# A change to a kernel

A Trainium2 kernel in raw Bass for eight cores. Each change is traced through the code before it is run; then its result is given, and at the end why.

## The inputs

From the reference program:

~~~python
D_MODEL = 1024
BATCH = 8
SEQ = 2048
DEPTH = 1
MLA_HEADS = D_MODEL // 128
QK_NOPE_DIM = 64
QK_ROPE_DIM = 32
V_HEAD_DIM = 64
Q_LORA_RANK = 3 * D_MODEL // 8
KV_LORA_RANK = D_MODEL // 4
MLA_WIDTH = MLA_HEADS * V_HEAD_DIM
CONV_CHANNELS = D_MODEL - MLA_WIDTH
CONV_WIDTH = 31
ROPE_THETA = 10000.0
Q_BLOCK = 128
N_EXPERTS = 16
CAPACITY_FACTOR = 2
D_FF_EXPERT = 2 * D_MODEL
IN_COLS = Q_LORA_RANK + KV_LORA_RANK + QK_ROPE_DIM + 2 * CONV_CHANNELS
DEEPNORM_ALPHA = (2.0 * DEPTH) ** 0.25
DEEPNORM_BETA = (8.0 * DEPTH) ** -0.25
LN_EPS = 1e-5
RMS_EPS = 1e-6
def setup_inputs(seed: int = 0) -> dict:
    key = jax.random.key(seed)
    ks = jax.random.split(key, 24)
    f32 = jnp.float32
    L = DEPTH
    def nrm(k, shape, scale):
        return jax.random.normal(k, shape, f32) * scale
    def gain(k, shape):
        return 1.0 + 0.02 * jax.random.normal(k, shape, f32)
    x = jax.random.normal(ks[0], (BATCH, SEQ, D_MODEL), f32)
    offsets = jax.random.randint(ks[1], (BATCH, 1), 0, 64, dtype=jnp.int32)
    positions = jnp.arange(SEQ, dtype=jnp.int32)[None, :] + offsets
    return {
        "x": x,
        "positions": positions,
        "emb_ln_g": gain(ks[2], (D_MODEL,)),
        "emb_ln_b": nrm(ks[3], (D_MODEL,), 0.02),
        "w_in": nrm(ks[4], (L, D_MODEL, IN_COLS), D_MODEL ** -0.5),
        "q_norm_g": gain(ks[5], (L, Q_LORA_RANK)),
        "w_qb": nrm(ks[6], (L, Q_LORA_RANK, MLA_HEADS * (QK_NOPE_DIM + QK_ROPE_DIM)), Q_LORA_RANK ** -0.5),
        "kv_norm_g": gain(ks[7], (L, KV_LORA_RANK)),
        "w_kvb": nrm(ks[8], (L, KV_LORA_RANK, MLA_HEADS * (QK_NOPE_DIM + V_HEAD_DIM)), KV_LORA_RANK ** -0.5),
        "conv_w": nrm(ks[9], (L, CONV_WIDTH, CONV_CHANNELS), CONV_WIDTH ** -0.5),
        "conv_b": nrm(ks[10], (L, CONV_CHANNELS), 0.02),
        "conv_ln_g": gain(ks[11], (L, CONV_CHANNELS)),
        "conv_ln_b": nrm(ks[12], (L, CONV_CHANNELS), 0.02),
        "w_o": nrm(ks[13], (L, MLA_WIDTH + CONV_CHANNELS, D_MODEL), D_MODEL ** -0.5 * DEEPNORM_BETA),
        "ln1_g": gain(ks[14], (L, D_MODEL)),
        "ln1_b": nrm(ks[15], (L, D_MODEL), 0.02),
        "w_router": nrm(ks[16], (L, D_MODEL, N_EXPERTS), D_MODEL ** -0.5),
        "w_gate": nrm(ks[17], (L, N_EXPERTS, D_MODEL, D_FF_EXPERT), D_MODEL ** -0.5),
        "w_up": nrm(ks[18], (L, N_EXPERTS, D_MODEL, D_FF_EXPERT), D_MODEL ** -0.5),
        "w_down": nrm(ks[19], (L, N_EXPERTS, D_FF_EXPERT, D_MODEL), D_FF_EXPERT ** -0.5 * DEEPNORM_BETA),
        "ln2_g": gain(ks[20], (L, D_MODEL)),
        "ln2_b": nrm(ks[21], (L, D_MODEL), 0.02),
    }
~~~

## The kernel

This version passes the check below. Parts that the changes do not touch are left out, as marked.

~~~python
import contextlib
import numpy as np
import ml_dtypes
import concourse.bass as bass
import concourse.mybir as mybir
from concourse.bass_utils import run_bass_kernel_spmd
F32 = mybir.dt.float32
BF16 = mybir.dt.bfloat16
I32 = mybir.dt.int32
AF = mybir.ActivationFunctionType
ALU = mybir.AluOpType
AX = mybir.AxisListType
S = 2048
D = 1024
NT = 16
H = 8
E = 16
CAP = 256
FF = 2048
ALPHA = float(2.0 ** 0.25)
LN_EPS = 1e-5
RMS_EPS = 1e-6
SCALE = float(96.0 ** -0.5)
PI = float(np.pi)
TWO_PI = float(2.0 * np.pi)
NBIS = 28
FG = 512
NCH = FF // FG
FPC = FG // 128
NWB = 5
PRE = [c for c in range(7, E * NCH) if c % 3 == 1]
class Arena:
    LO = 16512
    HI = 229344
    def __init__(self, nc):
        self.nc = nc
        self.free = [(self.LO, self.HI)]
        self.pending = []
        self.n = 0
        self.live = {}
    def alloc(self, name, shape, dtype, top=False):
        esz = 2 if dtype == BF16 else 4
        nbytes = esz
        for d_ in shape[1:]:
            nbytes *= d_
        nbytes = (nbytes + 63) // 64 * 64
        order = list(enumerate(self.free))
        for i, (lo, hi) in order[::-1] if top else order:
            if hi - lo >= nbytes:
                if top:
                    self.free[i] = (lo, hi - nbytes)
                    lo = hi - nbytes
                else:
                    self.free[i] = (lo + nbytes, hi)
                self.n += 1
                t = self.nc.alloc_sbuf_tensor_at("%s_%d" % (name, self.n), list(shape), dtype, offset=lo)
                self.live[id(t)] = (lo, lo + nbytes)
                return t
        raise RuntimeError("SBUF arena out of memory for %s (%d bytes) free=%s" % (name, nbytes, self.free))
# ... lines 60 to 65 stand in the diff
        out = []
        for lo, hi in segs:
            if lo == hi:
                continue
            if out and out[-1][1] == lo:
                out[-1] = (out[-1][0], hi)
            else:
                out.append((lo, hi))
        self.free = out
def build():
    nc = bass.Bass("TRN2", target_bir_lowering=False)
    ar = Arena(nc)
    st = contextlib.ExitStack()
    def sem(name):
        return st.enter_context(nc.semaphore(name))
    def din(name, shape, dtype=F32):
        return nc.dram_tensor(name, list(shape), dtype, kind="ExternalInput").ap()
    x_d = din("x", [S, D])
    pos_d = din("pos", [128, 512], I32)
    g0pk_d = din("emb_ln_g_pk", [128, 8])
    b0pk_d = din("emb_ln_b_pk", [128, 8])
    g0_d = din("emb_ln_g", [128, D])
    b0_d = din("emb_ln_b", [128, D])
    w_in_d = din("w_in", [D, 1696])
    qg_d = din("q_norm_g", [128, 3])
    wqb_d = din("w_qb", [384, 768])
    kvg_d = din("kv_norm_g", [128, 2])
    wkvb_d = din("w_kvb", [256, 1024])
    cw_d = din("conv_w", [128, 4 * 31])
    cb_d = din("conv_b", [128, 4])
    clg_d = din("conv_ln_g", [128, 4])
    clb_d = din("conv_ln_b", [128, 4])
    wo_d = din("w_o", [D, D])
    g1_d = din("ln1_g", [128, D])
    b1_d = din("ln1_b", [128, D])
    wr_d = din("w_router", [D, E])
    g1pk_d = din("ln1_g_pk", [128, 8])
    b1pk_d = din("ln1_b_pk", [128, 8])
    wgu_d = din("w_gu", [E * NCH, 128, 16 * FG])
    wd_d = din("w_down", [E * NCH, 128, FPC * D])
    g2_d = din("ln2_g", [128, D])
    b2_d = din("ln2_b", [128, D])
    c_identf_d = din("c_identf", [128, 128])
    c_identb_d = din("c_identb", [128, 128], BF16)
    c_iota_d = din("c_iota", [128, 256])
    c_ustr_d = din("c_ustr", [128, 128], BF16)
    c_invf_d = din("c_invf", [128, 1])
    c_tp_d = din("c_tp", [128, NT * 2], BF16)
    c_gmat_d = din("c_gmat", [128, 128])
    out_d = nc.dram_tensor("out", [S, D], F32, kind="ExternalOutput").ap()
    macc = nc.dram_tensor("moe_acc", [S, D], F32).ap()
    wgu_s = nc.dram_tensor("w_gu_bf16", [len(PRE), 128, 16 * FG], BF16).ap()
    wd_s = nc.dram_tensor("w_down_bf16", [len(PRE), 128, FPC * D], BF16).ap()
    psum = nc.alloc_psum_tensor("ps", [128, 4096], F32)
    psum_b = psum.bitcast(BF16)
    pst = [psum[:, i * 1024:(i + 1) * 1024] for i in range(4)]
    def bank(i):
        return psum[:, i * 512:(i + 1) * 512]
    def bankb(i):
        return psum_b[:, i * 1024:(i + 1) * 1024]
    def gate(e, ends):
        for s_, v_ in ends:
            e.wait_ge(s_, v_)
    def ln_tiles(nm, nrot):
        return [dict(st=ar.alloc(nm + "st", [128, 2, 6], F32), mv=ar.alloc(nm + "mv", [128, 2], F32), sd=ar.alloc(nm + "sd", [128, 1], F32),
                     rs=ar.alloc(nm + "rs", [128, 1], F32), nm=ar.alloc(nm + "nm", [128, 1], F32)) for _ in range(nrot)]
    def ln_free(lst):
        for d_ in lst:
            ar.release(d_["st"], d_["mv"], d_["sd"], d_["rs"], d_["nm"])
# ... lines 135 to 144 left out
    epsln = ar.alloc("epsln", [128, 1], F32)
# ... lines 146 to 165 left out
    sig = [ar.alloc("sig", [128, 512], F32) for _ in range(2)]
# ... lines 167 to 172 left out
    rsc = [ar.alloc("rsc", [128, 512], F32) for _ in range(2)]
    NR1 = 8
    NHB = 4
    xta = [ar.alloc("xt", [128, D], F32) for _ in range(NR1)]
    hb = [ar.alloc("hb", [128, D], BF16) for _ in range(NHB)]
    stA = [ar.alloc("stA", [128, 2, 6], F32) for _ in range(2)]
# ... lines 179 to 185 left out
    def cast_chunks(e, lo, hi):
        for i in range(lo, hi):
# ... lines 188 to 196 left out
    ld_row = [sem("ld_row%d" % i) for i in range(NR1)]
    def row_loads(passes, p):
        return 16 * sum(len(range(p, NT, ring)) for ring in passes if p < ring)
# ... lines 200 to 203 left out
    dve_dg = sem("dve_Dg")
# ... lines 205 to 219 left out
    def sp_s0(e):
# ... lines 221 to 230 left out
        for t in range(4, NR1):
            e.dma_start(out=xta[t][:], in_=x_d[t * 128:(t + 1) * 128, :]).then_inc(ld_xa[t], 16)
        for t in range(NR1, NR1 + 4):
            p = t % NR1
            e.wait_ge(dve_hb, t - NR1 + 1)
# ... lines 236 to 241 left out
        for t in range(NR1 + 4, NT):
            p = t % NR1
            e.wait_ge(dve_hb, t - NR1 + 1)
# ... lines 245 to 257 left out
    def pool_s0(e):
        e.memset(epsln[:], LN_EPS).then_inc(pool_c, 1)
# ... lines 260 to 266 left out
        e.wait_ge(ld_xa[(NT - 1) % NR1], 16 * ((NT - 1) // NR1 + 1))
# ... lines 268 to 274 left out
    def dve_s0(e):
        def stats(t):
            p = t % NR1
            e.wait_ge(ld_xa[p], 16 * (t // NR1 + 1))
            if t >= 2:
                e.wait_ge(dve_ag, t - 1)
            e.bn_stats(out=stA[t % 2][:, 0, :], in_=xta[p][:, 0:512])
            e.bn_stats(out=stA[t % 2][:, 1, :], in_=xta[p][:, 512:1024]).then_inc(dve_st, 1)
            e.wait_ge(dve_st, t + 1)
            e.bn_aggr(out=mvA[:, t, :], in_=stA[t % 2][:]).then_inc(dve_ag, 1)
        def apply(b):
# ... lines 286 to 288 left out
            for t in range(4 * b, 4 * b + 4):
                if t >= NHB:
                    e.wait_ge(pe_tr, t - NHB + 1)
                e.tensor_scalar(out=hb[t % NHB][:], in0=xta[t % NR1][:], scalar1=rsA[:, t:t + 1], scalar2=nmA[:, t:t + 1], op0=ALU.mult, op1=ALU.add).then_inc(dve_hb, 1)
        def glu(it):
            b, m = divmod(it, 4)
            e.wait_ge(act_sig, it + 1)
            e.tensor_tensor(out=hcp[:, m, 15 + b * 512:15 + (b + 1) * 512], in0=bank((it % 2) * 2), in1=sig[it % 2][:], op=ALU.mult).then_inc(dve_hcp, 1)
        def diag(m):
            e.tensor_tensor(out=Dg[:, m * 31:(m + 1) * 31, :], in0=identb[:].unsqueeze(1).to_broadcast([128, 31, 128]),
                            in1=cw[:, m * 31:(m + 1) * 31].unsqueeze(2).to_broadcast([128, 31, 128]), op=ALU.mult).then_inc(dve_dg, 1)
# ... lines 300 to 311 left out
        for i, shift in enumerate((0.0, PI / 2.0)):
            n = 2 + 10 * i
            e.wait_ge(dve_rr, n)
            e.tensor_scalar(out=rt0[:], in0=ang[:], scalar1=shift, scalar2=1.0 / TWO_PI, op0=ALU.add, op1=ALU.mult).then_inc(dve_rr, 1)
# ... lines 316 to 321 left out
            e.tensor_scalar(out=rt1[:], in0=ang[:], scalar1=shift, scalar2=None, op0=ALU.add).then_inc(dve_rr, 1)
            e.wait_ge(dve_rr, n + 4)
            e.scalar_tensor_tensor(out=rt1[:], in0=rt0[:], scalar=-TWO_PI, in1=rt1[:], op0=ALU.mult, op1=ALU.add).then_inc(dve_rr, 1)
# ... lines 325 to 327 left out
            e.scalar_tensor_tensor(out=rt1[:], in0=rt0[:], scalar=-TWO_PI, in1=rt1[:], op0=ALU.mult, op1=ALU.add).then_inc(dve_rr, 1)
# ... lines 329 to 331 left out
            e.scalar_tensor_tensor(out=rt1[:], in0=rt0[:], scalar=TWO_PI, in1=rt1[:], op0=ALU.mult, op1=ALU.add).then_inc(dve_rr, 1)
# ... lines 333 to 349 left out
    def act_s0(e):
        def rstd(b):
            e.wait_ge(dve_ag, 4 * b + 4)
            e.activation(out=sdA[:, 4 * b:4 * b + 4], in_=mvA[:, 4 * b:4 * b + 4, 1], func=AF.Ln, bias=epsln[:], scale=1.0).then_inc(act_ln, 1)
            e.wait_ge(act_ln, b + 1)
            e.activation(out=rsA[:, 4 * b:4 * b + 4], in_=sdA[:, 4 * b:4 * b + 4], func=AF.Exp, scale=-0.5).then_inc(act_rs, 1)
        def evac(b):
            e.wait_ge(pe_tr, 4 * b + 4)
            for k in range(8):
                e.activation(out=hT[:, k, b * 512:(b + 1) * 512], in_=bankb(4 + k // 2)[:, (k % 2) * 512:(k % 2 + 1) * 512], func=AF.Identity, bias=b0pk[:, k:k + 1], scale=g0pk[:, k:k + 1]).then_inc(act_hT, 1)
        def sigm(it):
            e.wait_ge(pe_glu, it + 1)
            if it >= 2:
                e.wait_ge(dve_hcp, it - 1)
            e.activation(out=sig[it % 2][:], in_=bank((it % 2) * 2 + 1), func=AF.Sigmoid).then_inc(act_sig, 1)
# ... lines 365 to 382 left out
    def pe_s0(e):
# ... lines 384 to 392 left out
        def glu(it):
            b, m = divmod(it, 4)
            pa = (it % 2) * 2
            if m == 0:
                e.wait_ge(act_hT, 8 * b + 8)
            if it >= 2:
                e.wait_ge(dve_hcp, it - 1)
# ... lines 400 to 415 left out
    ar.release(rt1, rti, *rsc, pos_i, invf, wc, *xta, *hb, *stA, mvA, sdA, g0pk, b0pk, *sig)
    ar.flush()
    convT = ar.alloc("convT", [128, 4, S], BF16, top=True)
    yc = [ar.alloc("yc", [128, 4, 512], F32) for _ in range(2)]
    ysq = [ar.alloc("ysq", [128, 512], F32) for _ in range(2)]
    cmean = [ar.alloc("cmean", [128, 512], F32) for _ in range(2)]
    cm2 = [ar.alloc("cm2", [128, 512], F32) for _ in range(2)]
    crstd = [ar.alloc("crstd", [128, 512], F32) for _ in range(2)]
    ctmp = [ar.alloc("ctmp", [128, 512], F32) for _ in range(2)]
# ... lines 425 to 433 left out
    def pool_s1(e):
        gate(e, end_s0)
# ... lines 436 to 440 left out
    def pe_s1(e):
        gate(e, end_s0)
        e.wait_ge(pool_edge, 2)
        e.wait_ge(pool_c, 4)
        for i in range(17):
            if i < 16:
                b, m = divmod(i, 4)
                if i < 4:
                    e.wait_ge(dve_dg, i + 1)
# ... lines 450 to 463 left out
    def act_s1(e):
        gate(e, end_s0)
        e.wait_ge(ld_conv, 48)
        for i in range(19):
            if i < 16:
# ... lines 469 to 472 left out
                e.activation(out=yc[b % 2][:, m, :], in_=bank(i % 2), func=AF.Identity, bias=cb[:, m:m + 1], scale=1.0)
                if i >= 2:
                    e.wait_ge(pe_stat, i - 1)
                e.activation(out=ysq[i % 2][:], in_=bank(i % 2), func=AF.Square, bias=cb[:, m:m + 1], scale=1.0).then_inc(act_ysq, 1)
            if i >= 6 and (i - 6) % 4 == 0:
                b = (i - 6) // 4
                e.wait_ge(dve_nb, 3 * b + 3)
                e.activation(out=crstd[b % 2][:], in_=cm2[b % 2][:], func=AF.Ln, bias=epsln[:], scale=1.0).then_inc(act_cln, 1)
                e.wait_ge(act_cln, b + 1)
                e.activation(out=crstd[b % 2][:], in_=crstd[b % 2][:], func=AF.Exp, scale=-0.5).then_inc(act_crs, 1)
                for m in range(4):
                    n = 4 * b + m
                    e.wait_ge(pool_cm, n + 1)
                    e.activation(out=convT[:, m, b * 512:(b + 1) * 512], in_=ctmp[m % 2][:], func=AF.Silu, bias=clb[:, m:m + 1], scale=clg[:, m:m + 1]).then_inc(act_silu, 1)
    def dve_s1(e):
        gate(e, end_s0)
        for m in range(2, 4):
            e.tensor_tensor(out=Dg[:, m * 31:(m + 1) * 31, :], in0=identb[:].unsqueeze(1).to_broadcast([128, 31, 128]),
                            in1=cw[:, m * 31:(m + 1) * 31].unsqueeze(2).to_broadcast([128, 31, 128]), op=ALU.mult).then_inc(dve_dg, 1)
# ... lines 492 to 509 left out
        for b in range(4):
# ... lines 511 to 517 left out
            e.scalar_tensor_tensor(out=cm2[pb][:], in0=bank(s1 + 1), scalar=1.0 / 512.0, in1=cm2[pb][:], op0=ALU.mult, op1=ALU.subtract).then_inc(dve_nb, 1)
            for m in range(4):
# ... lines 520 to 522 left out
                e.tensor_tensor(out=ctmp[m % 2][:], in0=yc[pb][:, m, :], in1=cmean[pb][:], op=ALU.subtract).then_inc(dve_sub, 1)
    end_s1 = [(act_silu, 16), (pe_stat, 16), (dve_sub, 16), (pool_cm, 16), (dve_wp, 25)]
    ar.release(wq_f, wkv_f, qg, kvg, hcp, cw, cb, clg, clb, Dg, *yc, *ysq, *cmean, *cm2, *crstd, *ctmp)
# ... lines 526 to 532 left out
    cqn = [ar.alloc("cqn", [128, 3, 512], BF16) for _ in range(2)]
    ckvn = [ar.alloc("ckvn", [128, 2, 512], BF16) for _ in range(2)]
    sqq = [ar.alloc("sqq", [128, 512], F32) for _ in range(3)]
# ... lines 536 to 567 left out
    def pool_s2(e):
        gate(e, end_s1)
# ... lines 570 to 574 left out
    def pe_s2(e):
        gate(e, end_s1)
# ... lines 577 to 670 left out
    def act_s2(e):
        gate(e, end_s1)
        def latent(b, c):
# ... lines 674 to 679 left out
            e.activation(out=(cqb[:, c, :] if c < 3 else ckvb[:, c - 3, :]), in_=bank(n % 2), func=AF.Copy)
# ... lines 681 to 684 left out
            e.activation(out=sqq[c % 3][:], in_=bank(n % 2), func=AF.Square).then_inc(act_sq, 1)
        def rms_q(b):
            e.wait_ge(pe_ss, 2 * b + 1)
            e.activation(out=rq[:], in_=bank(2), func=AF.Ln, bias=epsrms[:], scale=1.0 / 384.0).then_inc(act_rl, 1)
            e.wait_ge(act_rl, 2 * b + 1)
            e.activation(out=rq[:], in_=rq[:], func=AF.Exp, scale=-0.5).then_inc(act_rq, 1)
        def rms_k(b):
            e.wait_ge(pe_ss, 2 * b + 2)
            e.activation(out=rk[:], in_=bank(2), func=AF.Ln, bias=epsrms[:], scale=1.0 / 256.0).then_inc(act_rl, 1)
            e.wait_ge(act_rl, 2 * b + 2)
            e.activation(out=rk[:], in_=rk[:], func=AF.Exp, scale=-0.5).then_inc(act_rk, 1)
        def pair_q(b, p):
            bs = slice(b * 512, (b + 1) * 512)
            e.wait_ge(pe_q, 4 * b + p + 1)
            e.activation(out=qT[0:64, 2 * p, bs], in_=bank(6 + p % 2)[0:64, :], func=AF.Copy).then_inc(act_q, 1)
            e.activation(out=qT[64:128, 2 * p + 1, bs], in_=bank(6 + p % 2)[64:128, :], func=AF.Copy).then_inc(act_q, 1)
        for st_ in range(5):
# ... lines 702 to 719 left out
            if d >= 0:
                ds = slice(d * 512, (d + 1) * 512)
                for p in range(4):
                    e.wait_ge(pe_k, 4 * d + p + 1)
                    e.activation(out=kT[0:64, 2 * p, ds], in_=bank(6 + p % 2)[0:64, :], func=AF.Copy).then_inc(act_k, 1)
                for tt in range(4):
                    t = 4 * d + tt
                    e.wait_ge(pe_v, t + 1)
                    e.activation(out=vaug[:, t, :, 0:64], in_=bank(vbank[tt]).rearrange("p (h c) -> p h c", c=64), func=AF.Copy).then_inc(act_v, 1)
    def dve_s2(e):
        gate(e, end_s1)
# ... lines 731 to 743 left out
        def rope_q(b, g):
            rope_mul(b, g)
            r = rope_event(b, g)
            for q in range(4):
                h = 4 * g + (1, 3, 0, 2)[q]
                qs = slice(q * 32, (q + 1) * 32)
                e.tensor_tensor(out=qT[qs, h, b * 512:(b + 1) * 512], in0=t1[qs, :], in1=t2[qs, :], op=ALU.add).then_inc(dve_ra, 1)
        def rope_k(b):
# ... lines 752 to 754 left out
            e.tensor_tensor(out=kR[:], in0=t1[:], in1=t2[:], op=ALU.add).then_inc(dve_ra, 1)
# ... lines 756 to 758 left out
        def presum_a(b):
# ... lines 760 to 762 left out
            e.tensor_tensor(out=sqa[:], in0=sqq[0][:], in1=sqq[1][:], op=ALU.add).then_inc(dve_ps, 1)
        def presum_b(b):
            e.wait_ge(act_sq, 5 * b + 3)
            e.wait_ge(dve_ps, 3 * b + 1)
            e.tensor_tensor(out=sqa[:], in0=sqa[:], in1=sqq[2][:], op=ALU.add).then_inc(dve_ps, 1)
        def presum_k(b):
            e.wait_ge(act_sq, 5 * b + 5)
            e.wait_ge(pe_ss, 2 * b + 1)
            e.tensor_tensor(out=sqa[:], in0=sqq[0][:], in1=sqq[1][:], op=ALU.add).then_inc(dve_ps, 1)
# ... lines 772 to 803 left out
    ar.release(hT, wl, wlr, cqb, ckvb, *cqn, *ckvn, *sqq, sqa, rq, rk, t1, t2, kR, cosT, sinT, Wqn, Wqr, Wk2, Wv)
# ... lines 805 to 810 left out
    ptb = [ar.alloc("ptb", [128, UPG * 512], BF16) for _ in range(NPB)]
    rec = [ar.alloc("rec", [128, 4], F32) for _ in range(2)]
    wo = ar.alloc("wo", [128, 8, D], BF16)
    NXE = 11
    xs = [ar.alloc("xs", [128, D], F32) for _ in range(NXE)]
    g0 = ar.alloc("g0", [128, D], F32)
    g1 = ar.alloc("g1", [128, D], F32)
    b1 = ar.alloc("b1", [128, D], F32)
    bhl = ar.alloc("bhl", [64, D], BF16)
    wr = ar.alloc("wr", [128, 8, E], F32)
    wrg = ar.alloc("wrg", [128, 8, E], F32)
    g1pk = ar.alloc("g1pk", [128, 8], F32)
    b1pk = ar.alloc("b1pk", [128, 8], F32)
    b0x = xs[NXE - 1]
# ... lines 825 to 841 left out
    def pe_s3(e):
        gate(e, end_s2)
# ... lines 844 to 864 left out
    def pool_s3(e):
        gate(e, end_s2)
        e.dma_start(out=wo[:], in_=wo_d.rearrange("(k p) f -> p k f", p=128)).then_inc(ld_wo, 16)
        for dst, src in ((g0, g0_d), (b0x, b0_d), (g1, g1_d), (b1, b1_d), (g1pk, g1pk_d), (b1pk, b1pk_d)):
            e.dma_start(out=dst[:], in_=src).then_inc(ld_s5, 16)
        e.dma_start(out=wr[:], in_=wr_d.rearrange("(k p) f -> p k f", p=128)).then_inc(ld_s5, 16)
        for t in range(NXE):
            if t == NXE - 1:
# ... lines 873 to 877 left out
    def act_s3(e):
        gate(e, end_s2)
        for i in range(NGR):
# ... lines 881 to 883 left out
            e.activation(out=ptb[i % NPB][:, 0:len(group_units(i)) * 512], in_=score_tile(i), func=AF.Exp, scale=SCALE).then_inc(act_p, 1)
    def scaled_x(e, t):
        if t < NXE:
            e.wait_ge(ld_xe[t // 4], 16 * len(range(t // 4 * 4, min(t // 4 * 4 + 4, NXE))))
        else:
            e.wait_ge(ld_row[t - NR1], row_loads((NR1,), t - NR1) + 16)
        e.tensor_scalar(out=xs[t][:], in0=xs[t][:], scalar1=rsA[:, t:t + 1], scalar2=nmA[:, t:t + 1], op0=ALU.mult, op1=ALU.add).then_inc(dve_xn, 1)
        e.wait_ge(dve_xn, t + 1)
        e.tensor_tensor(out=xs[t][:], in0=xs[t][:], in1=g0[:], op=ALU.mult).then_inc(dve_xg, 1)
    def dve_s3(e):
        gate(e, end_s2)
        for g in range(32):
# ... lines 896 to 903 left out
            if g == 8:
# ... lines 905 to 910 left out
                e.tensor_tensor(out=bhl[32:64, :], in0=b0x[32:64, :], in1=bhl[32:64, :], op=ALU.subtract).then_inc(dve_p5, 1)
            if g == 10:
                e.tensor_scalar(out=g1[:], in0=g1[:], scalar1=ALPHA, scalar2=None, op0=ALU.mult).then_inc(dve_p5, 1)
                e.tensor_scalar(out=b1[:], in0=b1[:], scalar1=ALPHA, scalar2=None, op0=ALU.mult).then_inc(dve_p5, 1)
                for k in range(8):
                    e.tensor_scalar(out=wrg[:, k, :], in0=wr[:, k, :], scalar1=g1pk[:, k:k + 1], scalar2=None, op0=ALU.mult).then_inc(dve_p5, 1)
            if g >= 9 and g % 2 == 1 and (g - 9) // 2 < NXE:
                scaled_x(e, (g - 9) // 2)
    end_s3 = [(dve_o, 32), (pe_pv, NGR), (act_p, NGR)]
    ar.release(qT, kT, vaug, *ptb, *rec)
    ar.flush()
    h1b = ar.alloc("h1b", [128, NT, D], BF16)
    wgu = [ar.alloc("wgu", [128, 2, 8, FG], BF16)]
    wdb = [ar.alloc("wdb", [128, FPC, D], BF16)]
    xs = xs + [ar.alloc("xs", [128, D], F32) for _ in range(NT - NXE)]
    NAT = 4
    attnT = [ar.alloc("attnT", [128, 4, 128], BF16) for _ in range(NAT)]
    aff = ar.alloc("aff", [128, NT, E], F32)
    bcol = ar.alloc("bcol", [E, 1], F32)
    o32 = ar.alloc("o32", [64, 128], BF16)
    h1T = [ar.alloc("h1T", [128, D], F32) for _ in range(2)]
    lgT = [ar.alloc("lgT", [E, 128], F32) for _ in range(2)]
    smx = [ar.alloc("smx", [128, 1], F32) for _ in range(2)]
    nmx = [ar.alloc("nmx", [128, 1], F32) for _ in range(2)]
    ssum = [ar.alloc("ssum", [128, 1], F32) for _ in range(2)]
    srec = [ar.alloc("srec", [128, 1], F32) for _ in range(2)]
    sex = [ar.alloc("sex", [128, E], F32) for _ in range(2)]
    NRL = 4
    lnC = ln_tiles("lnC", NRL)
# ... lines 940 to 968 left out
    def load_up(e, c):
        s = c % NWB
        e.dma_start(out=wgu[s][:].rearrange("p u k f -> p (u k f)"), in_=wgu_d[c]).then_inc(ld_gu[s], 16)
    def load_down(e, c):
        s = c % NWB
        e.dma_start(out=wdb[s][:].rearrange("p j d -> p (j d)"), in_=wd_d[c]).then_inc(ld_dn[s], 16)
# ... lines 975 to 977 left out
    def sp_s5(e):
        gate(e, end_s3)
        for t in range(NXE, NT):
            e.dma_start(out=xs[t][:], in_=x_d[t * 128:(t + 1) * 128, :]).then_inc(ld_row[t - NR1], 16)
        for t in range(NT):
            e.wait_ge(pool_r, 2 * t + 2)
            e.dma_start(out=macc[t * 128:(t + 1) * 128, :], in_=xs[t][:]).then_inc(st_macc, 16)
    def pool_s5(e):
        gate(e, end_s3)
# ... lines 987 to 989 left out
        for t in range(NT):
# ... lines 991 to 994 left out
            e.tensor_tensor(out=xs[t][:], in0=xs[t][:], in1=b1[:], op=ALU.add).then_inc(pool_r, 1)
    def pe_s5(e):
        gate(e, end_s3)
# ... lines 998 to 1035 left out
        for k in range(8):
            i_ = e.matmul(bank(7)[0:E, 0:1], lhsT=wr[:, k, :], rhs=b1pk[:, k:k + 1], start=(k == 0), stop=(k == 7))
# ... lines 1038 to 1052 left out
    def act_s5(e):
        gate(e, end_s3)
        def copy_attn(t):
# ... lines 1056 to 1058 left out
            e.activation(out=attnT[t % NAT][:], in_=bankb(6)[:, 0:512].rearrange("p (k c) -> p k c", c=128), func=AF.Copy).then_inc(act_at, 1)
        copy_attn(0)
        e.wait_ge(dve_bc, 1)
        for w in range(NT + 3):
# ... lines 1063 to 1065 left out
            if t >= 0:
# ... lines 1067 to 1069 left out
                e.activation(out=lgT[t % 2][:], in_=bank(7)[0:E, 0:128], func=AF.Identity, bias=bcol[:], scale=1.0).then_inc(act_lg, 1)
            t = w
            if t < NT:
                T = lnC[t % NRL]
                e.wait_ge(dve_cag, t + 1)
                e.activation(out=T["sd"][:], in_=T["mv"][:, 1:2], func=AF.Ln, bias=epsln[:], scale=1.0).then_inc(act_cl, 1)
                e.wait_ge(act_cl, t + 1)
                e.activation(out=T["rs"][:], in_=T["sd"][:], func=AF.Exp, scale=-0.5).then_inc(act_crs5, 1)
                e.wait_ge(dve_cnm, t + 1)
                e.activation(out=xs[t][:], in_=xs[t][:], func=AF.Identity, bias=T["nm"][:], scale=T["rs"][:]).then_inc(act_zn, 1)
                e.wait_ge(act_zn, t + 1)
                e.activation(out=h1b[:, t, :], in_=xs[t][:], func=AF.Copy).then_inc(act_h1b, 1)
            t = w - 2
            if 0 <= t < NT:
# ... lines 1084 to 1086 left out
                e.activation(out=h1T[t % 2][:], in_=pst[2][:], func=AF.Copy).then_inc(act_h1T, 1)
            t = w - 3
            if t >= 0:
# ... lines 1090 to 1092 left out
                e.activation(out=sex[t % 2][:], in_=bank(7)[:, 128:128 + E], func=AF.Exp, bias=nmx[t % 2][:], scale=1.0).then_inc(act_se, 1)
    def dve_s5(e):
        gate(e, end_s3)
        e.wait_ge(pe_brow, 1)
        e.tensor_copy(out=bcol[:], in_=bank(7)[0:E, 0:1]).then_inc(dve_bc, 1)
        def finish_softmax(t):
            p = t % 2
            e.wait_ge(act_se, t + 1)
            e.tensor_reduce(out=ssum[p][:], in_=sex[p][:], axis=AX.X, op=ALU.add).then_inc(dve_sm, 1)
# ... lines 1102 to 1104 left out
            e.tensor_scalar(out=aff[:, t, :], in0=sex[p][:], scalar1=srec[p][:], scalar2=None, op0=ALU.mult).then_inc(dve_aff, 1)
        for w in range(NT + 4):
            t = w
            if t < NT:
                T = lnC[t % NRL]
                if t < NT - NXE:
                    scaled_x(e, NXE + t)
                for half in range(2):
# ... lines 1113 to 1116 left out
                    e.tensor_tensor(out=xs[t][:, hs], in0=xs[t][:, hs], in1=bank(2 * (t % 2) + half), op=ALU.add).then_inc(dve_z, 1)
# ... lines 1118 to 1120 left out
                e.bn_stats(out=T["st"][:, 0, :], in_=xs[t][:, 0:512])
                e.bn_stats(out=T["st"][:, 1, :], in_=xs[t][:, 512:1024]).then_inc(dve_cst, 1)
                e.wait_ge(dve_cst, t + 1)
                e.bn_aggr(out=T["mv"][:], in_=T["st"][:]).then_inc(dve_cag, 1)
            if w >= 4:
                finish_softmax(w - 4)
            if t < NT:
                e.wait_ge(act_crs5, t + 1)
                e.scalar_tensor_tensor(out=T["nm"][:], in0=T["mv"][:, 0:1], scalar=-1.0, in1=T["rs"][:], op0=ALU.mult, op1=ALU.mult).then_inc(dve_cnm, 1)
# ... lines 1130 to 1137 left out
    ar.release(rsA, nmA, attn_tok, *attnT, convT, wo, wr, wrg, g0, g1, b1, bcol, bhl, o32, *xs, *h1T, *lgT, *smx, *nmx, *ssum, *srec, *sex)
    ln_free(lnC)
    ar.flush()
    wgu = wgu + [ar.alloc("wgu", [128, 2, 8, FG], BF16) for _ in range(NWB - 1)]
    wdb = wdb + [ar.alloc("wdb", [128, FPC, D], BF16) for _ in range(NWB - 1)]
    A8 = ar.alloc("A8", [128, 256], F32)
    junk = [ar.alloc("junk", [128, 256], F32) for _ in range(3)]
# ... lines 1145 to 1155 left out
    posm = ar.alloc("posm", [128, NT * E], F32)
    ahl = ar.alloc("ahl", [128, NT * E, 4], BF16)
# ... lines 1158 to 1162 left out
    def load_precast(e, c):
        s = c % NWB
        i = PRE.index(c)
        e.dma_start(out=wgu[s][:].rearrange("p u k f -> p (u k f)"), in_=wgu_s[i]).then_inc(ld_pg[s], 16)
        e.dma_start(out=wdb[s][:].rearrange("p j d -> p (j d)"), in_=wd_s[i]).then_inc(ld_pg[s], 16)
    def nth_of_slot(c):
        return len([b for b in range(c % NWB, c + 1, NWB) if (b in PRE) == (c in PRE)])
    def sp_s6(e):
        gate(e, end_s5)
        e.wait_ge(precast, 32 * len(PRE))
    def pool_s6(e):
        gate(e, end_s5)
        for c in range(1, NWB):
            load_chunk(e, c)
    def dve_s6(e):
        gate(e, end_s5)
        for h in range(2):
            e.tensor_copy(out=affp[:, h, :].rearrange("p (e g) -> p e g", g=8), in_=aff[:, h::2, :].rearrange("p g e -> p e g")).then_inc(dve_tk, 1)
# ... lines 1181 to 1189 left out
        for i in range(1, NRD + 1):
# ... lines 1191 to 1193 left out
            for j in range(3):
                e.tensor_scalar(out=junk[j][:], in0=A8[:], scalar1=cand[:, j:j + 1], scalar2=None, op0=ALU.is_ge, op1=ALU.add, accum_out=cnt[:, j:j + 1]).then_inc(dve_tk, 1)
# ... lines 1196 to 1198 left out
            e.tensor_scalar(out=ge3[:], in0=bank(1 + i % 2)[:, 0:3], scalar1=float(CAP) - 0.5, scalar2=None, op0=ALU.is_ge, op1=ALU.add, accum_out=nge[:]).then_inc(dve_tk, 1)
            e.wait_ge(dve_tk, n + 5)
            e.scalar_tensor_tensor(out=thr[:], in0=nge[:], scalar=step, in1=thr[:], op0=ALU.mult, op1=ALU.add).then_inc(dve_tk, 1)
            e.wait_ge(dve_tk, n + 6)
            e.tensor_scalar(out=cand[:], in0=jvec[:], scalar1=step * 0.25, scalar2=thr[:], op0=ALU.mult, op1=ALU.add).then_inc(dve_tk, 1)
# ... lines 1204 to 1210 left out
        affv = aff[:].rearrange("p t e -> p (t e)")
        e.wait_ge(ld_tk, 32)
        e.tensor_copy(out=ahl[:, :, 0], in_=affv).then_inc(dve_tk, 1)
        e.wait_ge(dve_tk, n + 4)
        e.tensor_tensor(out=ahl[:, :, 1], in0=affv, in1=ahl[:, :, 0], op=ALU.subtract).then_inc(dve_tk, 1)
        e.tensor_copy(out=ahl[:].rearrange("p (t e) c -> p t e c", e=E)[:, :, :, 2:4], in_=tp[:].unsqueeze(2).to_broadcast([128, NT, E, 2])).then_inc(dve_tk, 1)
        e.wait_ge(pe_tk, NRD + 3)
        e.scalar_tensor_tensor(out=posm[:], in0=bank(5)[:, 0:NT * E], scalar=1.0, in1=mask_tok[:], op0=ALU.add, op1=ALU.mult).then_inc(dve_tk, 1)
        e.wait_ge(dve_tk, n + 7)
        e.tensor_scalar(out=posm[:], in0=posm[:], scalar1=-1.0, scalar2=None, op0=ALU.add).then_inc(dve_tk, 1)
    def pe_s6(e):
        gate(e, end_s5)
# ... lines 1223 to 1240 left out
    ar.release(A8, *junk, gmat, cand, jvec, thr, cnt, cnt2, ge3, nge, gmatb, mask8, mask_tok, tp, affp)
    ar.flush()
    Pm = [ar.alloc("Pm", [128, NT, CAP], BF16) for _ in range(2)]
    NIX = 4
    NYG = 5
    gate_w = [ar.alloc("gate", [128, 2], F32) for _ in range(NIX)]
    gi = [ar.alloc("gi", [128, 8], F32) for _ in range(NIX)]
    idxf = [ar.alloc("idxf", [128, 2], F32) for _ in range(NIX)]
    idxi = [ar.alloc("idxi", [128, 2], I32) for _ in range(NIX)]
    xgT = ar.alloc("xgT", [128, 8, CAP], BF16)
    yg = [ar.alloc("yg", [128, D], F32) for _ in range(NYG)]
    sa = [ar.alloc("sa", [128, CAP], F32) for _ in range(2)]
    actT = [ar.alloc("actT", [128, CAP], BF16) for _ in range(4)]
# ... lines 1254 to 1257 left out
    pe_ga = sem("pe_gather")
# ... lines 1259 to 1266 left out
    def pe_s7(e):
        gate(e, end_s6)
        def slots(x):
# ... lines 1270 to 1273 left out
            for ct in range(2):
                for t in range(NT):
                    i_ = e.matmul(mb[:, ct * 4:ct * 4 + 4], lhsT=Pm[x % 2][:, t, ct * 128:(ct + 1) * 128], rhs=ahl[:, t * E + x, :], start=(t == 0), stop=(t == NT - 1))
            i_.then_inc(pe_gt, 1)
        def gather(x):
            for dk in range(8):
# ... lines 1280 to 1284 left out
                for t in range(NT):
                    i_ = e.matmul(mb[:, 0:CAP], lhsT=h1b[:, t, dk * 128:(dk + 1) * 128], rhs=Pm[x % 2][:, t, :], start=(t == 0), stop=(t == NT - 1))
                i_.then_inc(pe_ga, 1)
        def gateup(x, ft):
# ... lines 1289 to 1302 left out
            for k in range(8):
                e.matmul(gb[:, 0:CAP], lhsT=wgu[s][:, 0, k, j * 128:(j + 1) * 128], rhs=xgT[:, k, :], start=(k == 0), stop=(k == 7))
            for k in range(8):
                i_ = e.matmul(gb[:, CAP:2 * CAP], lhsT=wgu[s][:, 1, k, j * 128:(j + 1) * 128], rhs=xgT[:, k, :], start=(k == 0), stop=(k == 7))
            i_.then_inc(pe_gu, 1)
        def down(x, ft):
# ... lines 1309 to 1317 left out
            for ct in range(2):
                for dh in range(2):
                    i_ = e.matmul(pst[ct][:, dh * 512:(dh + 1) * 512], lhsT=actT[n % 4][:, ct * 128:(ct + 1) * 128], rhs=wdb[s][:, j, dh * 512:(dh + 1) * 512], start=(ft == 0), stop=(ft == NT - 1))
# ... lines 1321 to 1325 left out
                gateup(x, ft)
                if ft >= SKEW:
                    down(x, ft - SKEW)
            if x + 1 < E:
                slots(x + 1)
            for ft in range(NT - SKEW, NT):
                down(x, ft)
            if x + 1 < E:
                gather(x + 1)
    def act_s7(e):
        gate(e, end_s6)
        for x in range(E):
            for dk in range(8):
                e.wait_ge(pe_ga, 8 * x + dk + 1)
                e.activation(out=xgT[:, dk, :], in_=bank(6 + (9 * x + 1 + dk) % 2)[:, 0:CAP], func=AF.Identity, bias=b1pk[:, dk:dk + 1], scale=g1pk[:, dk:dk + 1]).then_inc(act_xg, 1)
            for ft in range(NT):
                n = x * NT + ft
                e.wait_ge(pe_gu, n + 1)
                if n >= 2:
                    e.wait_ge(dve_at, n - 1)
                e.activation(out=sa[ft % 2][:], in_=bank(4 + ft % 2)[:, 0:CAP], func=AF.Silu).then_inc(act_sa, 1)
            e.wait_ge(pe_d, NT * (x + 1))
            e.wait_ge(dve_ix, 3 * (x + 1))
            for ct in range(2):
                n = 2 * x + ct
                if n >= NYG:
                    e.wait_ge(scat, 32 * ((n - NYG) // 2 + 1))
                e.activation(out=yg[n % NYG][:], in_=pst[ct][:], func=AF.Copy, scale=gate_w[x % NIX][:, ct:ct + 1]).then_inc(act_y, 1)
    def dve_s7(e):
        gate(e, end_s6)
        def onehot(x, t):
            if t == 0 and x >= 2:
                e.wait_ge(pe_ga, 8 * (x - 1))
            e.tensor_scalar(out=Pm[x % 2][:, t, :], in0=iota_c[:], scalar1=posm[:, t * E + x:t * E + x + 1], scalar2=None, op0=ALU.is_equal).then_inc(dve_pm, 1)
        def slot_index(x):
            q = x % NIX
            if x >= NIX:
                e.wait_ge(act_y, 2 * (x - NIX + 1))
                e.wait_ge(scat, 32 * (x - NIX + 1))
            e.wait_ge(pe_gt, x + 1)
            e.tensor_copy(out=gi[q][:], in_=bank(6 + (9 * x) % 2)[:, 0:8]).then_inc(dve_gi, 1)
            giv = gi[q][:].rearrange("p (c f) -> p c f", f=4)
            e.wait_ge(dve_gi, x + 1)
            e.tensor_tensor(out=gate_w[q][:], in0=giv[:, :, 0], in1=giv[:, :, 1], op=ALU.add).then_inc(dve_ix, 1)
            e.scalar_tensor_tensor(out=idxf[q][:], in0=giv[:, :, 2], scalar=128.0, in1=giv[:, :, 3], op0=ALU.mult, op1=ALU.add).then_inc(dve_ix, 1)
            e.wait_ge(dve_ix, 3 * x + 2)
            e.tensor_copy(out=idxi[q][:], in_=idxf[q][:]).then_inc(dve_ix, 1)
        for t in range(NT):
            onehot(0, t)
        slot_index(0)
        for x in range(E):
            for ft in range(NT):
                n = x * NT + ft
                e.wait_ge(act_sa, n + 1)
                if n >= 4:
                    e.wait_ge(pe_d, n - 3)
                e.tensor_tensor(out=actT[n % 4][:], in0=bank(4 + ft % 2)[:, CAP:2 * CAP], in1=sa[ft % 2][:], op=ALU.mult).then_inc(dve_at, 1)
                if x + 1 < E:
# ... lines 1384 to 1394 stand in the diff
            for g in range(NCH):
                c = x * NCH + g
                if c + NWB < E * NCH and c + NWB not in PRE:
                    e.wait_ge(pe_d, FPC * (c + 1))
                    load_chunk(e, c + NWB)
            e.wait_ge(act_y, 2 * x + 2)
            e.wait_ge(dve_ix, 3 * (x + 1))
            if x >= 1:
                e.wait_ge(scat, 32 * x)
            for ct in range(2):
# ... lines 1405 to 1491 stand in the diff
        sp_s6(e)
        sp_s7(e)
        sp_s8(e)
    def pool_program(e):
        pool_s0(e)
        pool_s1(e)
        pool_s2(e)
        pool_s3(e)
# ... lines 1500 to 1506 stand in the diff
        pe_s2(e)
        pe_s3(e)
        pe_s5(e)
        pe_s6(e)
        pe_s7(e)
    def act_program(e):
        act_s0(e)
        act_s1(e)
        act_s2(e)
        act_s3(e)
        act_s5(e)
        act_s7(e)
        act_s8(e)
    def dve_program(e):
        dve_s0(e)
        dve_s1(e)
        dve_s2(e)
        dve_s3(e)
        dve_s5(e)
        dve_s6(e)
        dve_s7(e)
        dve_s8(e)
    with st:
        sp_program(nc.sync)
        pool_program(nc.gpsimd)
        act_program(nc.scalar)
        dve_program(nc.vector)
        pe_program(nc.tensor)
    return nc
def _consts():
    bf = ml_dtypes.bfloat16
    ident = np.eye(128, dtype=np.float32)
    iota = np.broadcast_to(np.arange(256, dtype=np.float32)[None, :], (128, 256)).copy()
    ustr = np.triu(np.ones((128, 128), dtype=np.float32), k=1)
    half = 16
    invf = (np.float32(10000.0) ** (-np.arange(half, dtype=np.float32) / np.float32(half))).astype(np.float32)
    invf = np.concatenate([invf] * 8).reshape(128, 1)
    tp = np.zeros((128, 16, 2), dtype=np.float32)
    tp[:, :, 0] = np.arange(16, dtype=np.float32)[None, :]
    tp[:, :, 1] = np.arange(128, dtype=np.float32)[:, None]
    return {
        "c_identf": ident, "c_identb": ident.astype(bf), "c_iota": iota,
        "c_ustr": ustr.astype(bf), "c_invf": invf, "c_tp": tp.reshape(128, 32).astype(bf), "c_gmat": np.kron(np.eye(16, dtype=np.float32), np.ones((8, 8), dtype=np.float32)),
    }
def _bc(v):
    return np.ascontiguousarray(np.broadcast_to(np.asarray(v, dtype=np.float32).reshape(1, -1), (128, v.size)))
def _pk(v, k):
    return np.ascontiguousarray(np.asarray(v, dtype=np.float32).reshape(k, 128).T)
def _pack_gu(wg, wu):
    out = np.empty((E, NCH, 128, 2, 8, FG), np.float32)
    out[:, :, :, 0] = wg.reshape(E, 8, 128, NCH, FG).transpose(0, 3, 2, 1, 4)
    out[:, :, :, 1] = wu.reshape(E, 8, 128, NCH, FG).transpose(0, 3, 2, 1, 4)
    return out.reshape(E * NCH, 128, 16 * FG)
def _pack_down(wd):
    return np.ascontiguousarray(wd.reshape(E, NCH, FPC, 128, D).transpose(0, 1, 3, 2, 4)).reshape(E * NCH, 128, FPC * D)
_CACHE = {}
def make_in_maps(inputs, cores):
    f = lambda a: np.ascontiguousarray(np.asarray(a))
# ... lines 1565 to 1580 left out
    for c in cores:
# ... lines 1582 to 1584 left out
        maps.append(m)
    return maps
def kernel(**inputs):
# ... lines 1588 to 1590 left out
    cores = list(range(8))
# ... lines 1592 to 1595 left out
~~~

## The check

Each version is built for the chip and then run in the instruction-level simulator with its race detector on. The run must end, and the outputs must be finite and agree with the reference within bounds. A version can fail by a data race, a semaphore race, a deadlock, NaN or inf, wrong values, a read of memory that it has not written, or a refusal by the build. The simulator fills memory that was never written with NaN and refuses most reads of bytes that still belong to an earlier tile. The race detector takes semaphore waits and drains, with what follows from them, as order. Queue order serves between TensorE's matmuls and transposes, except in the row-tile case below; on another engine it does not order a compute instruction's write after an earlier compute instruction's read, whatever the distance. It also counts as data races, when nothing orders them, two engines on one PSUM bank and 32-partition quadrant, reads included; two matmuls from different row tiles of one tiling mode into one bank and quadrant; and two Pool instructions in which different Q7 cores both read or both write the same 16 partitions, the cores being counted from each operand's start partition. A wait on an engine's compute instruction covers its earlier compute instructions. Most reads of SBUF or PSUM bytes last written under another tensor's name are refused, padding included.

## Change 1, to the kernel above

~~~diff
--- before.py
+++ after.py
@@ -60,6 +60,21 @@
     def release(self, *tiles):
         for t in tiles:
             self.pending.append(self.live.pop(id(t)))
+    def over(self, name, shape, dtype, tiles):
+        spans = sorted(self.live.pop(id(t)) for t in tiles)
+        for (a0, a1), (b0, b1) in zip(spans, spans[1:]):
+            assert a1 == b0
+        lo, hi = spans[0][0], spans[-1][1]
+        nbytes = 2 if dtype == BF16 else 4
+        for d_ in shape[1:]:
+            nbytes *= d_
+        assert lo + nbytes <= hi
+        if lo + nbytes < hi:
+            self.pending.append((lo + nbytes, hi))
+        self.n += 1
+        t = self.nc.alloc_sbuf_tensor_at("%s_%d" % (name, self.n), list(shape), dtype, offset=lo)
+        self.live[id(t)] = (lo, lo + nbytes)
+        return t
     def flush(self):
         segs = sorted(self.free + self.pending)
         self.pending = []
@@ -1384,11 +1399,16 @@
                     onehot(x + 1, ft)
             if x + 1 < E:
                 slot_index(x + 1)
+    gb2 = ar.over("gb2", [128, 2, D], F32, [Pm[0]])
+    ld_g2 = sem("ld_g2")
     def sp_s7(e):
         for c in PRE:
             if c >= NWB:
                 e.wait_ge(pe_d, FPC * (c - NWB + 1))
                 load_precast(e, c)
+        e.wait_ge(pe_ga, 8 * (E - 1))
+        e.dma_start(out=gb2[:, 0, :], in_=g2_d).then_inc(ld_g2, 16)
+        e.dma_start(out=gb2[:, 1, :], in_=b2_d).then_inc(ld_g2, 16)
     def pool_s7(e):
         gate(e, end_s6)
         for x in range(E):
@@ -1405,87 +1425,82 @@
                 e.indirect_dma_start(out=macc, out_offset=bass.IndirectOffsetOnAxis(ap=idxi[x % NIX][:, ct:ct + 1], axis=0),
                                      in_=yg[(2 * x + ct) % NYG][:], in_offset=None, bounds_check=S - 1, oob_is_err=True, compute_op=ALU.add).then_inc(scat, 16)
     end_s7 = [(scat, 16 * 2 * E), (dve_ix, 3 * E), (dve_at, NT * E), (act_y, 2 * E), (pe_d, NT * E)]
-    ar.release(h1b, *Pm, *gate_w, *gi, *idxf, *idxi, xgT, *yg, *sa, *actT, *wgu, *wdb, posm, ahl, aff, g1pk, b1pk)
+    ar.release(h1b, Pm[1], *gate_w, *gi, *idxf, *idxi, xgT, *yg, *sa, *actT, *wgu, *wdb, posm, ahl, aff, g1pk, b1pk)
     ar.flush()
-    g2 = ar.alloc("g2", [128, D], F32)
-    b2 = ar.alloc("b2", [128, D], F32)
-    NR7 = 6
-    rt = [ar.alloc("rt", [128, D], F32) for _ in range(NR7)]
-    ot = [ar.alloc("ot", [128, D], F32) for _ in range(NR7)]
-    lnD = ln_tiles("lnD", NR7)
-    ld_g2 = sem("ld_g2")
+    rt = [ar.alloc("rt", [128, D], F32) for _ in range(NT)]
+    sq = [ar.alloc("sq", [128, D], F32) for _ in range(2)]
+    lnD = ln_tiles("lnD", NT)
     ld_rt = ld_row
-    st_out = [sem("st_out%d" % i) for i in range(NR7)]
+    st_out = sem("st_out")
     dve_dst = sem("dve_dstats")
     dve_dag = sem("dve_daggr")
-    dve_dnm = sem("dve_dnmr")
+    dve_ug = sem("dve_ugain")
     dve_ot = sem("dve_out")
+    act_dms = sem("act_dmoments")
     act_dln = sem("act_dln")
     act_drs = sem("act_drstd")
-    act_dxn = sem("act_dxn")
-    pool_dg = sem("pool_dgain")
+    def rt_landed(t):
+        p = t % NR1
+        return row_loads((NR1,), p) + (16 if p + NR1 >= NXE else 0) + 16 * (t // NR1 + 1)
+    def on_dve(t):
+        return t % 3 == 0
+    def nth_on_act(t):
+        return len([u for u in range(t + 1) if not on_dve(u)])
     def sp_s8(e):
         gate(e, end_s7)
-        e.dma_start(out=g2[:], in_=g2_d).then_inc(ld_g2, 16)
-        e.dma_start(out=b2[:], in_=b2_d).then_inc(ld_g2, 16)
-        for t in range(NR7):
-            e.dma_start(out=rt[t][:], in_=macc[t * 128:(t + 1) * 128, :]).then_inc(ld_rt[t], 16)
         for t in range(NT):
-            p = t % NR7
+            if t >= NR1:
+                e.wait_ge(ld_rt[t - NR1], rt_landed(t - NR1))
+            e.dma_start(out=rt[t][:], in_=macc[t * 128:(t + 1) * 128, :]).then_inc(ld_rt[t % NR1], 16)
+        for t in range(NT):
             e.wait_ge(dve_ot, t + 1)
-            e.dma_start(out=out_d[t * 128:(t + 1) * 128, :], in_=ot[p][:]).then_inc(st_out[p], 16)
-            if t + NR7 < NT:
-                e.dma_start(out=rt[p][:], in_=macc[(t + NR7) * 128:(t + NR7 + 1) * 128, :]).then_inc(ld_rt[p], 16)
-        for p in range(NR7):
-            e.wait_ge(st_out[p], 16 * len(range(p, NT, NR7)))
-    def pool_s8(e):
-        gate(e, end_s7)
-        e.wait_ge(ld_g2, 32)
-        for t in range(NT):
-            r_ = rt[t % NR7]
-            e.wait_ge(act_dxn, t + 1)
-            e.tensor_tensor(out=r_[:], in0=r_[:], in1=g2[:], op=ALU.mult).then_inc(pool_dg, 1)
+            e.dma_start(out=out_d[t * 128:(t + 1) * 128, :], in_=rt[t][:]).then_inc(st_out, 16)
+        e.wait_ge(st_out, 16 * NT)
     def act_s8(e):
         gate(e, end_s7)
-        for it in range(NT + 1):
-            t = it
-            if t < NT:
-                T = lnD[t % NR7]
-                e.wait_ge(dve_dag, t + 1)
+        for t in range(NT):
+            T = lnD[t]
+            if on_dve(t):
+                e.wait_ge(dve_dag, t // 3 + 1)
                 e.activation(out=T["sd"][:], in_=T["mv"][:, 1:2], func=AF.Ln, bias=epsln[:], scale=1.0).then_inc(act_dln, 1)
-                e.wait_ge(act_dln, t + 1)
-                e.activation(out=T["rs"][:], in_=T["sd"][:], func=AF.Exp, scale=-0.5).then_inc(act_drs, 1)
-            t = it - 1
-            if 0 <= t < NT:
-                r_ = rt[t % NR7]
-                T = lnD[t % NR7]
-                e.wait_ge(dve_dnm, t + 1)
-                e.activation(out=r_[:], in_=r_[:], func=AF.Identity, bias=T["nm"][:], scale=T["rs"][:]).then_inc(act_dxn, 1)
+            else:
+                n = 3 * (nth_on_act(t) - 1)
+                e.wait_ge(ld_rt[t % NR1], rt_landed(t))
+                e.activation(out=sq[0][:], in_=rt[t][:], func=AF.Identity, accum_out=T["mv"][:, 0:1]).then_inc(act_dms, 1)
+                e.wait_ge(act_dms, n + 1)
+                e.activation(out=T["nm"][:], in_=T["mv"][:, 0:1], func=AF.Copy, scale=-1.0 / D).then_inc(act_dms, 1)
+                e.wait_ge(act_dms, n + 2)
+                e.activation(out=sq[1][:], in_=rt[t][:], func=AF.Square, bias=T["nm"][:], scale=1.0, accum_out=T["mv"][:, 1:2]).then_inc(act_dms, 1)
+                e.wait_ge(act_dms, n + 3)
+                e.activation(out=T["sd"][:], in_=T["mv"][:, 1:2], func=AF.Ln, bias=epsln[:], scale=1.0 / D).then_inc(act_dln, 1)
+            e.wait_ge(act_dln, t + 1)
+            e.activation(out=T["rs"][:], in_=T["sd"][:], func=AF.Exp, scale=-0.5).then_inc(act_drs, 1)
     def dve_s8(e):
         gate(e, end_s7)
         e.wait_ge(ld_g2, 32)
-        for it in range(NT + 2):
+        for it in range(NT + 3):
             t = it
-            if t < NT:
-                p = t % NR7
-                T = lnD[p]
-                e.wait_ge(ld_rt[p], row_loads((NR1,), p) + (16 if p + NR1 >= NXE else 0) + 16 * (t // NR7 + 1))
-                e.bn_stats(out=T["st"][:, 0, :], in_=rt[p][:, 0:512])
-                e.bn_stats(out=T["st"][:, 1, :], in_=rt[p][:, 512:1024]).then_inc(dve_dst, 1)
-                e.wait_ge(dve_dst, t + 1)
+            if t < NT and on_dve(t):
+                T = lnD[t]
+                e.wait_ge(ld_rt[t % NR1], rt_landed(t))
+                e.bn_stats(out=T["st"][:, 0, :], in_=rt[t][:, 0:512])
+                e.bn_stats(out=T["st"][:, 1, :], in_=rt[t][:, 512:1024]).then_inc(dve_dst, 1)
+                e.wait_ge(dve_dst, t // 3 + 1)
                 e.bn_aggr(out=T["mv"][:], in_=T["st"][:]).then_inc(dve_dag, 1)
-            t = it - 1
-            if 0 <= t < NT:
-                T = lnD[t % NR7]
-                e.wait_ge(act_drs, t + 1)
-                e.scalar_tensor_tensor(out=T["nm"][:], in0=T["mv"][:, 0:1], scalar=-1.0, in1=T["rs"][:], op0=ALU.mult, op1=ALU.mult).then_inc(dve_dnm, 1)
             t = it - 2
             if 0 <= t < NT:
-                p = t % NR7
-                e.wait_ge(pool_dg, t + 1)
-                if t >= NR7:
-                    e.wait_ge(st_out[p], 16 * (t // NR7))
-                e.tensor_tensor(out=ot[p][:], in0=rt[p][:], in1=b2[:], op=ALU.add).then_inc(dve_ot, 1)
+                T = lnD[t]
+                if on_dve(t):
+                    e.wait_ge(dve_dag, t // 3 + 1)
+                    e.scalar_tensor_tensor(out=rt[t][:], in0=rt[t][:], scalar=T["mv"][:, 0:1], in1=gb2[:, 0, :], op0=ALU.subtract, op1=ALU.mult).then_inc(dve_ug, 1)
+                else:
+                    e.wait_ge(act_dms, 3 * nth_on_act(t))
+                    e.scalar_tensor_tensor(out=rt[t][:], in0=rt[t][:], scalar=T["nm"][:], in1=gb2[:, 0, :], op0=ALU.add, op1=ALU.mult).then_inc(dve_ug, 1)
+            t = it - 3
+            if 0 <= t < NT:
+                e.wait_ge(act_drs, t + 1)
+                e.wait_ge(dve_ug, t + 1)
+                e.scalar_tensor_tensor(out=rt[t][:], in0=rt[t][:], scalar=lnD[t]["rs"][:], in1=gb2[:, 1, :], op0=ALU.mult, op1=ALU.add).then_inc(dve_ot, 1)
     def sp_program(e):
         sp_s0(e)
         sp_s5(e)
@@ -1500,7 +1515,6 @@
         pool_s5(e)
         pool_s6(e)
         pool_s7(e)
-        pool_s8(e)
     def pe_program(e):
         pe_s0(e)
         pe_s1(e)
~~~

### Trace

1. The hunks in order.
 - `Arena.over` pops live spans, asserts they touch, and makes a tensor at their base.
 - `gb2` goes over `Pm[0]`; `ld_g2` is created earlier; `sp_s7` gains a `pe_ga` wait and two DMAs.
 - The release drops `Pm[0]`. g2, b2, `ot` and the 6-deep ring go; `rt` and `lnD` become 16 deep, and `sq` (2) is new.
 - Semaphores: `st_out` becomes one; `dve_ug` and `act_dms` come; `dve_dnm`, `act_dxn` and `pool_dg` go.
 - `sp_s8`, `act_s8` and `dve_s8` are rewritten; `pool_s8` and its call are removed.

2. `over`, in bytes. `Pm[0]` is `[128, NT, CAP]` BF16: 16·256·2 = 8192. `gb2` is `[128, 2, D]` F32: 2·1024·4 = 8192. So `lo + nbytes == hi`: the assert holds and nothing goes to pending. The later release names `Pm[1]` only, so the popped id is not popped twice, and `gb2` stays live while `rt` is placed. Stage 8 needs 16·4096 + 2·4096 + 16·5·64 = 78848 bytes, far less than the wgu and wdb slots just released.

3. Could the `gb2` DMA overwrite `Pm[0]` while PE still reads it? `Pm[x % 2]` uses slot 0 for even x, last x=14. `pe_ga` rises 8 per expert, so x=14's gather ends at 8·15 = 120, and `e.wait_ge(pe_ga, 8 * (E - 1))` asks for exactly 120. `slots(14)` is issued ahead of `gather(14)` on PE, where the Trainium skill says matmuls start and complete in program order. DVE's `onehot(14, t)` writes feed that gather; `onehot(15, t)` goes to slot 1, and `if x + 1 < E` stops any x=16. PE's wait on `dve_pm` is in unprinted lines of passing code, and the change leaves it alone. The overwrite comes after every user.

4. Can that SP wait block? The last `PRE` chunk is 61, so SP has already waited for `pe_d` 4·57 = 228, inside expert 14. `gather(14)` comes before expert 14's gateup, so 120 has been reached by then. PE needs nothing from SP after chunk 61, so there is no cycle.

5. `ld_g2`: two DMAs of 16, with the only wait at 32 in `dve_s8`. Both halves of `gb2` have landed under that name before the first read.

6. Row semaphores. For p=0 the passes before stage 8 give `row_loads((NR1,), 0)` = 32. For p=3..7 the xs loads t=11..15 add 16, matching `p + NR1 >= NXE`. The stage now uses p=6 and 7 as well: `scaled_x` already waits on `ld_row[6]` and `ld_row[7]` for 32+16 = 48 at t=14 and 15, so the starting counts agree. Then `rt_landed(0)`=48, `rt_landed(8)`=64, `rt_landed(7)`=64, `rt_landed(15)`=80. Could two loads on one semaphore fill each other's count? The skill warns of that for DMAs in flight together. SP waits `ld_rt[t - NR1]` at `rt_landed(t - NR1)` before issuing row t, so the second starts only after the first landed.

7. Reuse of released bytes by `rt`, `sq` and `lnD`. SP, ACT and DVE each begin with `gate(e, end_s7)`: scat 512, dve_ix 48, dve_at 256, act_y 32, pe_d 256. That covers the scatters' reads of `yg` and `idxi`, all down matmuls, and DVE's earlier `posm` reads. Weight DMAs precede the matmuls that consume them. Reads of `macc` come after every scatter.

8. ACT by hand. t=0: `dve_dag` ≥ 1, Ln, `act_dln` ≥ 1, Exp. t=1: `nth_on_act`=1, n=0; Identity sums into `mv[:,0:1]` (act_dms 1), wait 1; Copy by -1/1024 into `nm` (2), wait 2; Square with bias `nm` sums into `mv[:,1:2]` (3), wait 3; Ln with scale 1/D. t=2: n=3, with waits 4, 5, 6. t=14 is the tenth ACT tile: n=27, last wait 30. DVE tiles are 0,3,6,9,12,15. `act_dln` rises once per tile, so t+1 is right.
 The shared dumps: `sq[0]` is rewritten at t=2 after act_dms 1 was waited, and `sq[1]` after 3 was waited; neither is read. Each tile owns its `mv`, `nm`, `sd` and `rs`.

9. Is the accumulator output legal and fresh per call? The skill says an ACTIVATE can give an accumulator output along the free dim. Whether `accum_out` starts from zero each time is not stated there; each call names its own column and the ordinary meaning is one call's sum. This remains a small open risk.

10. DVE races. For t=0, `bn_stats` reads `rt[0]`, then the in-place `scalar_tensor_tensor` writes it. Queue order alone would not serve; `dve_dag` ≥ 1 is waited again in that branch and covers both statistics reads. For t=1, ACT reads `rt[1]` twice; `act_dms` ≥ 3 covers Square, and through it ACT's `ld_rt` wait covers the landing. The last operation waits `act_drs` t+1 and `dve_ug` t+1, so both `rs` and the previous write are complete. At it=18 it handles t=15 with counts 16 and 16. Operands are SBUF fp32 starting at partition 0, so the two-quadrant hazard does not arise.

11. Arithmetic. DVE tiles: (x − mean)·g, then ·rs + b. ACT tiles: (x + nm)·g with nm = −sum/D; variance is Σ(x−mean)²/D. Both equal the layer norm the old chain made.

12. Deadlock in stage 8. DVE at `it` wants ACT results for tile it−2 and `rs` for it−3. ACT for those needs statistics of tiles ≤ it−2, issued earlier on DVE. SP issues all loads before waiting on `dve_ot`, and the loads depend only on earlier loads. No loop forms.

13. Output and the removed Pool stage. Each store waits `dve_ot` t+1, and no `rt` slot is reused, so the dropped per-slot `st_out` waits have nothing left to guard. The final wait is 256 = 16·16. Nothing printed waits on the deleted semaphores.

14. Weighing. The riskiest new access is the DMA into `gb2` over `Pm[0]` while experts still run; `e.wait_ge(pe_ga, 8 * (E - 1))` closes it. Next is the in-place write of `rt`, closed by the `dve_dag` and `act_dms` waits. Only the accumulator's starting value is unproved. The forecast is a pass.

Verdict before the run: it passes the check (chance of passing: 88 in 100).

### Result

The version passed the check. It also gave the right result on a Trainium2 chip.

## Why change 1 passed

A near version failed with a data race:

~~~text
RaceCondition: Single-core race (core 0)
READ(rt_223_265) without proper synchronization with prior op WRITE(rt_223_265) which is DVE instruction #1364, but this READ is only synchronized with DVE instructions through #1362.
[cut]
~~~

From that version to this one:

~~~diff
--- before.py
+++ after.py
@@ -1435,5 +1435,5 @@
     dve_dst = sem("dve_dstats")
     dve_dag = sem("dve_daggr")
-    dve_dg = sem("dve_dgain")
+    dve_ug = sem("dve_ugain")
     dve_ot = sem("dve_out")
     act_dms = sem("act_dmoments")
@@ -1493,12 +1493,12 @@
                 if on_dve(t):
                     e.wait_ge(dve_dag, t // 3 + 1)
-                    e.scalar_tensor_tensor(out=rt[t][:], in0=rt[t][:], scalar=T["mv"][:, 0:1], in1=gb2[:, 0, :], op0=ALU.subtract, op1=ALU.mult).then_inc(dve_dg, 1)
+                    e.scalar_tensor_tensor(out=rt[t][:], in0=rt[t][:], scalar=T["mv"][:, 0:1], in1=gb2[:, 0, :], op0=ALU.subtract, op1=ALU.mult).then_inc(dve_ug, 1)
                 else:
                     e.wait_ge(act_dms, 3 * nth_on_act(t))
-                    e.scalar_tensor_tensor(out=rt[t][:], in0=rt[t][:], scalar=T["nm"][:], in1=gb2[:, 0, :], op0=ALU.add, op1=ALU.mult).then_inc(dve_dg, 1)
+                    e.scalar_tensor_tensor(out=rt[t][:], in0=rt[t][:], scalar=T["nm"][:], in1=gb2[:, 0, :], op0=ALU.add, op1=ALU.mult).then_inc(dve_ug, 1)
             t = it - 3
             if 0 <= t < NT:
                 e.wait_ge(act_drs, t + 1)
-                e.wait_ge(dve_dg, t + 1)
+                e.wait_ge(dve_ug, t + 1)
                 e.scalar_tensor_tensor(out=rt[t][:], in0=rt[t][:], scalar=lnD[t]["rs"][:], in1=gb2[:, 1, :], op0=ALU.mult, op1=ALU.add).then_inc(dve_ot, 1)
     def sp_program(e):
~~~

The near version broke at the wait between the two in-place passes over `rt[t]` on the Vector engine. The first pass increments `dve_ug`; the second reads the same bytes after `e.wait_ge(dve_ug, t + 1)`. The check's text counts semaphore waits and drains as order and names queue order as serving only between TensorE instructions; the message shows that Vector's queue order did not serve here. The Trainium skill's Vector page says that the DRAIN does not make a same-engine read after a write safe, and that AWS's compiler treats such a read as needing a semaphore.

That count is sound only on a semaphore starting at zero. `build()` already has `dve_dg = sem("dve_Dg")`, incremented by the diagonal builds of stages 0 and 1; PE waits there up to 4. The stage functions are closures called at the end of `build()`, so the near version's second `dve_dg = sem("dve_dgain")` rebound the name for all of them. Its stage 8 wait was then at least four counts ahead, and `t + 1` was met before tile t's write finished.

The message fits: a write of an `rt` tile by DVE #1364, with the read ordered only through #1362. The tile is likely `rt[1]`: tile 3's `dve_dst` wait covers its second `bn_stats`, then come `bn_aggr` and tile 1's first pass, two instructions later. The new name `dve_ug` keeps the two counts apart. That the fresh name cures it is shown by the passing run.

The trace in hindsight. The forecast was right. Step 10 decided it, since it names the wait on `dve_ug` t+1 between the two passes. Its conclusion rests on an untested assumption, that the semaphore's name is new within `build()` and starts at zero; the near version failed exactly there, and step 13 checked only the deleted names. Step 14 ranked the `gb2` overwrite first, which its quoted `pe_ga` wait does close. Step 3 left PE's `dve_pm` wait to unprinted lines. Step 9's doubt about the accumulator's start is settled for this kernel: the simulator gave right values, and the chip run separately gave the right result.

To carry over. When a change adds a semaphore in a function whose stages are closures called at the end, check that its Python name is not already bound there: a rebinding merges the earlier stages' increments into the new count, and waits then pass early.
